# A change to a kernel

A Trainium2 kernel in raw Bass. Each change is traced through the code before it is run; then its result is given, and at the end why.

## The inputs

From the reference program:

~~~python
D_MODEL = 1024
BATCH = 1
SEQ = 2048
DEPTH = 1
GDN_HEAD_DIM = 128
GDN_WIDTH = D_MODEL // 2
GDN_HEADS = GDN_WIDTH // GDN_HEAD_DIM
GDN_CONV = 4
CHUNK = 64
SC_WIDTH = D_MODEL - GDN_WIDTH
SC_GROUPS = 8
SC_CONV = 3
MIX_WIDTH = GDN_WIDTH + SC_WIDTH
IN_COLS = 4 * GDN_WIDTH + 2 * GDN_HEADS + 3 * SC_WIDTH
N_MEM = 256
XATTN_HEADS = 4
XATTN_HEAD_DIM = D_MODEL // XATTN_HEADS
D_FF = ((8 * D_MODEL + 3 * 256 - 1) // (3 * 256)) * 256
EPS = 1e-6
kernel_name = "hybrid_gdn_shortconv_memxattn_block"
_drawn_inputs = setup_inputs
def setup_inputs(seed: int = 0) -> dict:
    key = jax.random.key(seed)
    ks = jax.random.split(key, 24)
    f32 = jnp.float32
    L = DEPTH
    def dense(k, fan_in, shape):
        return jax.random.normal(k, shape, f32) * (fan_in ** -0.5)
    def gain(k, n):
        return 1.0 + 0.02 * jax.random.normal(k, (L, n), f32)
    dt = jnp.exp(jax.random.uniform(ks[5], (L, GDN_HEADS), f32, np.log(1e-3), np.log(1e-1)))
    return {
        "x": jax.random.normal(ks[0], (BATCH, SEQ, D_MODEL), f32),
        "mem": jax.random.normal(ks[1], (BATCH, N_MEM, D_MODEL), f32),
        "norm_mix_g": gain(ks[2], D_MODEL),
        "w_in": dense(ks[3], D_MODEL, (L, D_MODEL, IN_COLS)),
        "conv_qkv_w": dense(ks[4], GDN_CONV, (L, GDN_CONV, 3 * GDN_WIDTH)),
        "a_log": jnp.log(jax.random.uniform(ks[6], (L, GDN_HEADS), f32, 1.0, 16.0)),
        "dt_bias": dt + jnp.log(-jnp.expm1(-dt)),
        "gdn_norm_g": gain(ks[7], GDN_HEAD_DIM),
        "conv_sc_w": dense(ks[8], SC_CONV, (L, SC_CONV, SC_WIDTH)),
        "sc_norm_g": gain(ks[9], SC_WIDTH),
        "w_out": dense(ks[10], MIX_WIDTH, (L, MIX_WIDTH, D_MODEL)),
        "norm_x_g": gain(ks[11], D_MODEL),
        "norm_mem_g": gain(ks[12], D_MODEL),
        "w_xq": dense(ks[13], D_MODEL, (L, D_MODEL, D_MODEL)),
        "w_xk": dense(ks[14], D_MODEL, (L, D_MODEL, D_MODEL)),
        "w_xv": dense(ks[15], D_MODEL, (L, D_MODEL, D_MODEL)),
        "w_xo": dense(ks[16], D_MODEL, (L, D_MODEL, D_MODEL)),
        "norm_ffn_g": gain(ks[17], D_MODEL),
        "w_gate": dense(ks[18], D_MODEL, (L, D_MODEL, D_FF)),
        "w_up": dense(ks[19], D_MODEL, (L, D_MODEL, D_FF)),
        "w_down": dense(ks[20], D_FF, (L, D_FF, D_MODEL)),
        "norm_final_g": 1.0 + 0.02 * jax.random.normal(ks[21], (D_MODEL,), f32),
    }
def setup_inputs(seed=0):
    import zlib
    import numpy as np
    out = dict(_drawn_inputs(seed))
    spreads = {}
    factors = {'gdn_norm_g': 7.845,
     'sc_norm_g': 4.825,
     'norm_x_g': 8.0,
     'norm_mem_g': 8.0,
     'norm_ffn_g': 4.748,
     'norm_final_g': 2.747}
    for name, (base, spread) in spreads.items():
        noise = np.random.default_rng([zlib.crc32(name.encode()), seed]).standard_normal(out[name].shape)
        drawn = base * np.exp(spread * noise) if base else spread * noise
        out[name] = __import__('jax').numpy.asarray(drawn.astype(out[name].dtype))
    for name, factor in factors.items():
        out[name] = (out[name] * factor).astype(out[name].dtype)
    return out
~~~

## The kernel

This version passes the check below. Parts that the changes do not touch are left out, as marked.

~~~python
import concourse.bass as bass
from concourse import mybir
from contextlib import ExitStack
f32 = mybir.dt.float32
f32r = mybir.dt.float32r
ACT = mybir.ActivationFunctionType
ALU = mybir.AluOpType
AX = mybir.AxisListType
P = 128
SEQ = 2048
D = 1024
KT = D // P
HALF = 1024
NHALF = SEQ // HALF
TT = HALF // P
CH = 512
NCH = HALF // CH
NH = 4
HD = 128
N_MEM = 256
# ... lines 21 to 25 left out
EPS = 1e-6
# ... lines 27 to 48 left out
GD = {n: i + 1 for i, n in enumerate(
    "copy a neg min bmin w1 wm eq mx rc l1 l2 l3 sp g b1 b2 gc gl fd nb nn".split())}
GATE_DVE = len(GD)
GATE_ACT = 6
CONV_OUT = [1 + g // 4 for g in range(6)]
CONV_OUT_PER = [2, 2, 1, 1]
# ... lines 55 to 69 left out
HALF_COMBINED = len(COMBINED) + 4 * (NF - 1)
PREP_RAW = ["raw_ready0", "raw_ready1", "prep_raw2", "prep_raw3"]
# ... lines 72 to 78 stand in the diff
                 g_mix, g_mem, g_x, g_ffn, g_fin, out):
    ctx = ExitStack()
    with ctx:
        cursor = [16512]
        def sb(name, shape, dt=f32, at=None):
            size = 4
            for s in shape[1:]:
                size *= s
            size = (size + 31) // 32 * 32
            if at is None:
                at = cursor[0]
                cursor[0] += size
            else:
                at, at_list = at[0], at
                at_list[0] += size
            assert at + size <= 229344, (name, at + size)
            return nc.alloc_sbuf_tensor_at(name, shape, dt, offset=at)
        def sem(name):
            return ctx.enter_context(nc.semaphore(name))
        ident = sb("ident", [P, P])
        ones = sb("ones", [P, P])
        three_halves = sb("three_halves", [P, 1])
        group_ones = sb("group_ones", [P, P])
        ones_r = sb("ones_r", [P, P], f32r)
        upto = sb("upto", [P, P])
# ... lines 104 to 119 left out
        G = {k: sb("gate_" + k, [P, TT, NH]) for k in
# ... lines 121 to 159 left out
        mix_even_hi = sb("mix_even_hi", [P, 2, HALF], f32r, at=[act_hi_at])
        mix_even_lo = sb("mix_even_lo", [P, 2, HALF], f32r, at=[act_hi_at + 8192])
        mix_one_hi = sb("mix_one_hi", [P, 2, HALF], f32r, at=[act_hi_at + 16384])
        mix_one_lo = sb("mix_one_lo", [P, 2, HALF], f32r, at=[act_hi_at + 24576])
# ... lines 164 to 169 left out
        sc_u = sb("sc_u", [P, 2 + HALF], at=z)
# ... lines 171 to 190 left out
        on = osq
        gc_rows = sb("gc_rows", [TT * NH, P], at=[z[0]])
        oo = sb("oo", [P, NH, P], at=z)
        zz = sb("zz", [P, 2, NH, P], at=z)
# ... lines 195 to 200 stand in the diff
        z = [cursor[0]]
# ... lines 202 to 228 left out
        PS = ctx.enter_context(nc.psum_tensor("PS", [P, 8, 512], f32))
# ... lines 230 to 235 left out
        S = {}
# ... lines 237 to 244 left out
        sems("ab_full0 ab_full1 ab_out abt_full gate_step_dve gate_step_act gate_gc_full")
        for b in range(4):
            sems(f"qkvz_full{b} qkvz_out{b}")
        sems("halo_in conv_step conv_ready halo_out stage_ready st_stored0 st_stored1")
        sems("gct_ready gc_stored ldg ld0 ld1 ldz0 ldz1 sq_ready sqh_ready sql_ready rln_ready rn_ready gu_ready diff_ready egb_ready relu_ready "
# ... lines 250 to 261 left out
        def bank(b, n=1):
            return PS[:, b:b + n, :] if n > 1 else PS[:, b, :]
        def flat(ap):
            return ap.rearrange("p a b -> p (a b)")
# ... lines 266 to 337 left out
        def prep_halves(item):
# ... lines 339 to 343 left out
            if kind == "v":
                cols = slice(2 * N_MEM, 3 * N_MEM)
# ... lines 346 to 368 left out
        def gate(name, m):
            return over_tokens(G[name][:, bass.ds(m, 1), :].rearrange("p n h -> p (n h)"))
# ... lines 371 to 384 left out
        def newtons(pool, half, which):
            for t in range(TT):
# ... lines 387 to 400 stand in the diff
            pool.wait_ge(S["dec_ready"], n + 1)
# ... lines 402 to 407 left out
            pool.tensor_tensor(dec[par][:, 1, :, :], dec[par][:, 1, :, :], over_heads(upto[:, :]),
                               ALU.mult).then_inc(S["decm_ready"], 1)
        def chunk_pool(pool, half, m, par, j, last, split_lo):
            n = half * TT + m
            n_u = unit(half, U_MIX + j * 3)
            def blocks(l):
# ... lines 414 to 416 left out
                elif l == 2:
# ... lines 418 to 427 left out
            for step in STEPS:
# ... lines 429 to 432 left out
                    blocks(int(step[1]) + 2)
# ... lines 434 to 440 stand in the diff
                    decays_pool(pool, n + 1, m + 1, 1 - par)
        def part_lo(pool, half, j, s, k):
            hi, lo = part[k]
            pool.wait_ge(S["w_hi_ready"], part_no(half, j, s, k) + 1)
            pool.tensor_tensor(lo[:, :], part_source(s, k), hi[:, :].bitcast(f32), ALU.subtract)\
                .then_inc(S["w_lo_ready"], 1)
        def down_lo(pool, half, j, s):
            for i in range(4):
                hi, lo = (down if i < 2 else mid)[s]
                src = (gu_raw if i < 2 else mid_raw)[s][i % 2]
                pool.wait_ge(S["w_hi_ready"], down_no(half, j, s, i) + 1)
                pool.tensor_tensor(lo[:, i % 2, :], src[:, :], hi[:, i % 2, :].bitcast(f32),
                                   ALU.subtract).then_inc(S["w_lo_ready"], 1)
        def gates_act(act, half):
            dve, own = S["gate_step_dve"], S["gate_step_act"]
            k = half * GATE_ACT
            d = half * GATE_DVE
            act.wait_ge(dve, d + GD["min"])
            act.activation(G["t1"][:, :, :], G["t1"][:, :, :], ACT.Exp).then_inc(own, 1)
            act.wait_ge(dve, d + GD["bmin"])
            act.activation(G["beta"][:, :, :], G["beta"][:, :, :], ACT.Exp).then_inc(own, 1)
            act.wait_ge(dve, d + GD["w1"])
            act.activation(G["t3"][:, :, :], G["t2"][:, :, :], ACT.Ln).then_inc(own, 1)
        def gates_act_late(act, half):
            dve, own = S["gate_step_dve"], S["gate_step_act"]
            d = half * GATE_DVE
            act.wait_ge(dve, d + GD["fd"])
            act.activation(G["egc"][:, :, :], G["gc"][:, :, :], ACT.Exp).then_inc(own, 1)
            act.activation(G["elast"][:, :, :], G["t0"][:, :, :], ACT.Exp).then_inc(own, 1)
            act.activation(G["fdec"][:, :, :], G["t1"][:, :, :], ACT.Exp).then_inc(own, 1)
        def silu_store(act, half, j, R, g):
            u, c = g // 2, g % 2
            act.wait_ge(S["conv_ready"], R * 6 + g + 1)
            act.wait_ge(S[f"st_stored{c}"], (R * 4 + g // 2) * 16)
            act.activation(stage[:, c, :], conv_acc[:, c, :], ACT.Silu)\
                .then_inc(S["stage_ready"], 1)
            act.wait_ge(S["stage_ready"], R * 8 + g + 1)
            store_stage(act, half, j, u, c)
        def store_stage(act, half, j, u, c):
            act.dma_start(qkvz_d[u, bass.ds(j, 1), :, bass.ds(half * HALF + c * CH, CH)]
                          .rearrange("n p c -> p (n c)"), stage[:, c, :])\
                .then_inc(S[f"st_stored{c}"], 16)
        def silu_z(act, half, j, R, g):
            c, b = g % 2, g % 4
            act.wait_ge(S[f"qkvz_full{b}"], R * 2 + g // 4 + 1)
            act.wait_ge(S[f"st_stored{c}"], (R * 4 + 3) * 16)
            act.activation(stage[:, c, :], bank(b), ACT.Silu).then_inc(S["stage_ready"], 1)
# ... lines 488 to 503 stand in the diff
                          gc_rows[:, :]).then_inc(S["gc_stored"], 16)
        def load_gc(act, half, m):
            act.dma_start(gcb[:, :, :].rearrange("p h t -> p (h t)"),
                          gc_d[bass.ds(half * TT + m, 1), :].broadcast_to([P, NH * P]))\
                .then_inc(S["ldg"], 16)
        def load_z(act, half, m, par):
            act.dma_start(zz[:, par, :, :], qkvz_d[3, :, :, bass.ds(half * HALF + m * P, P)]
# ... lines 511 to 515 left out
        def mix_source(i, k):
            if i == 1:
                return mix_third[:, :] if k == 0 else flat(sc_y[:, :, :])
# ... lines 519 to 521 left out
        def load_third(act, half):
            act.dma_start(mix_third[:, :], mix_d[NH + 2, :, bass.ds(half * HALF, HALF)])\
                .then_inc(S["mix_in0"], 16)
        def load_mix(act, half, kk):
            act.dma_start((mix_first if kk < 2 else mixraw)[:, kk % 2, :],
                          mix_d[(kk + KT // 2) % KT, :, bass.ds(half * HALF, HALF)])\
                .then_inc(S[f"mix_in{kk % 2}"], 16)
        def gc_loads(half, m):
# ... lines 530 to 544 stand in the diff
            if first:
                act.wait_ge(S["gc_full"], half + 1)
                act.wait_ge(S["diff_ready"], n + 1)
            else:
                act.wait_ge(S["ldg"], gc_loads(half, m))
                act.wait_ge(S["o_full"], n - 1)
            act.activation(hflat(ge[:, par, :, :]),
                           bank(7) if first else hflat(gcb[:, :, :]), ACT.Exp)\
                .then_inc(S["egb_ready"], 1)
        def relus(act, n, par, finished):
            act.wait_ge(S["diff_ready"], n + 1)
            act.wait_ge(S["am_ready"], finished * 6)
            act.wait_ge(S["o_full"], finished)
            for i, sign in enumerate((1.0, -1.0)):
                act.activation(hflat(dec[par][:, i, :, :]), hflat(diff[:, :, :]), ACT.Relu,
                               scale=sign).then_inc(S["relu_ready"], 1)
        def exp_decays(act, n, par):
# ... lines 562 to 571 stand in the diff
            act.activation(pair(rn[:, :, :, :]), pair(rn[:, :, :, :]), ACT.Exp, scale=-0.5)\
                .then_inc(S["rn_ready"], 1)
        def rms_estimate(act, n):
            act.wait_ge(S["ost_ready"], n + 1)
            act.activation(ost["l"][:, :], ost["t"][:, :], ACT.Ln).then_inc(S["oln_ready"], 1)
# ... lines 577 to 579 left out
        def store_o(act, half, m):
            act.wait_ge(S["oo_ready"], half * TT + m + 1)
            act.dma_start(mix_d[0:NH, :, bass.ds(half * HALF + m * P, P)]
# ... lines 583 to 586 left out
        def sc_rms(act, R, c, b=2):
            act.wait_ge(S["scn_full"], R * 2 + c + 1)
            act.activation(sc_acc[:, c, :], bank(b), ACT.Ln, bias=EPS, scale=1.0 / 64)\
# ... lines 590 to 593 left out
        def store_sc(act, half, j, c):
            act.wait_ge(S["scyn_ready"], (half * 4 + j) * 2 + c + 1)
            act.dma_start(mix_d[bass.ds(j + 4, 1), :, bass.ds(half * HALF + c * CH, CH)]
                          .rearrange("n p t -> p (n t)"), sc_y[:, c, :])\
# ... lines 598 to 612 stand in the diff
            for step in STEPS:
                l = int(step[1]) if step[0] in "yx" else 0
                if step == "gram":
# ... lines 616 to 619 left out
                    if not last:
                        act.wait_ge(S["vt_full"], n)
                        load_chunk(act, half, m + 1, 1 - par)
                        act.wait_ge(S["diff_ready"], n + 1)
                        act.wait_ge(S["egb_ready"], n + 1)
# ... lines 625 to 627 left out
                if step[0] == "y":
                    act.wait_ge(S["y_full"], n * 6 + l)
                    act.wait_ge(S["xy_full"], n * 6 + l - 1)
                    for e in range(2):
                        half_p = slice(e * 64, e * 64 + 64)
                        act.activation(Ym[half_p, :, half_p],
                                       bank(3)[half_p, 0:2 * P].rearrange("p (q c) -> p q c", q=2)
                                       [:, :, half_p], ACT.Copy).then_inc(S["ym_ready"], 1)
                    act.wait_ge(S["xt_full"], n * 6 + l)
                    act.activation(hflat(Tm[:, :, :]), bank(2 if l == 1 else 5)[:, 0:2 * P],
                                   ACT.Copy).then_inc(S["t_ready"], 1)
                if step == "y6" and not last:
                    ln_norms(act, n + 1)
                if par == 0 and step == "y2":
                    act.wait_ge(S["sc_full0"], R * 3 + 1)
                    act.wait_ge(S["sc_halo_out"], R)
                    act.activation(sc_u[:, 2:2 + CH], bank(0), ACT.Copy).then_inc(S["c_out"], 1)
                if par == 0 and step == "y6":
                    act.wait_ge(S["sc_full1"], R * 3 + 1)
                    act.activation(sc_u[:, 2 + CH:2 + 2 * CH], bank(1), ACT.Copy)\
# ... lines 648 to 681 left out
                if step == "w":
                    act.wait_ge(S["w_full"], n + 1)
                    act.wait_ge(S["vn_full"], n)
                    act.activation(hflat(wt[:, :, :]), bank(7), ACT.Copy).then_inc(S["wt_ready"], 1)
# ... lines 686 to 721 left out
        def prep_hi(act, item):
            act.wait_ge(S["pr_full"], PREP[item] + 1)
            src, hi, lo = prep_halves(item)
            if item[0] == "p":
                i = int(item[1:])
                act.wait_ge(S[f"pr_stored{i % 4}"], i // 4 * 16)
                act.activation(hi[:, 0:CH], src[:, 0:CH], ACT.Copy).then_inc(S["pr_hi"], 1)
            else:
                act.activation(hi, src, ACT.Copy).then_inc(S["pr_hi"], 1)
# ... lines 731 to 801 left out
        def group_hi(act, half, g):
            act.wait_ge(S[f"tr_full{g % 2}"], group_count(half, g) + 1)
            act.activation(group_halves(g)[0], group_out(g), ACT.Copy).then_inc(S["tr_hi"], 1)
        def part_hi(act, half, j, s, k, first=False):
# ... lines 806 to 816 left out
        def first_down_hi(act, half, k):
            if k == 1:
                act.wait_ge(S["raw_ready0"], down_loads(half, 0, 0) - 32)
                act.wait_ge(S["prod_full"], prods(half, NPAIR - 1, 1, 0))
                for i in range(2):
                    act.activation(down[0][0][:, i, :], gu_raw[0][i][:, :], ACT.Copy)                        .then_inc(S["w_hi_ready"], 1)
            if k == 3:
                act.wait_ge(S["raw_ready0"], down_loads(half, 0, 0))
                act.wait_ge(S["prod_full"], prods(half, NPAIR - 1, 1, 1))
                for i in range(2):
                    act.activation(mid[0][0][:, i, :], mid_raw[0][i][:, :], ACT.Copy)                        .then_inc(S["w_hi_ready"], 1)
        def down_hi(act, half, j, s):
# ... lines 829 to 831 left out
            for i in range(4):
                dst = (down if i < 2 else mid)[s][0]
                src = (gu_raw if i < 2 else mid_raw)[s][i % 2]
                act.activation(dst[:, i % 2, :], src[:, :], ACT.Copy).then_inc(S["w_hi_ready"], 1)
        def gate_up_act(act, half, j, s, following):
# ... lines 837 to 840 left out
            for k in range(SPLITS):
                if k == 1:
                    act.wait_ge(S["prod_full"], prods(half, j, s, 1))
                    act.wait_ge(S[f"a_stored{s}"], 32 * (half * NPAIR + j))
                    act.activation(copied[s][0][:, :], bank(1), ACT.Copy).then_inc(S["copied"], 1)
# ... lines 846 to 850 left out
        def gates_dve(dve, half, late):
# ... lines 852 to 858 stand in the diff
                if wait_act:
                    dve.wait_ge(sact, k + wait_act)
                op().then_inc(own, 1)
# ... lines 862 to 872 stand in the diff
                return
# ... lines 874 to 893 left out
            step("sp", lambda: dve.scalar_tensor_tensor(flat(g["t3"]), flat(g["t0"]), 0.0,
                                                        flat(g["t3"]), ALU.max, ALU.add))
            step("g", lambda: dve.tensor_tensor(g["g"], g["t3"], tile_nega, ALU.mult))
            step("b1", lambda: dve.tensor_scalar(g["beta"], g["beta"], 1.0, None, ALU.add), 2)
            step("b2", lambda: dve.reciprocal(g["beta"], g["beta"]))
        def conv_dve(dve, R, j, u, c, g, ci):
            b = g % 4
            dve.wait_ge(S[f"qkvz_out{b}"], CONV_OUT[g] + R * CONV_OUT_PER[b])
            dve.wait_ge(S["halo_in"], R * 3 + u + 1)
            dve.wait_ge(S["stage_ready"], R * 8 + g - 1 if g >= 2 else R * 8)
# ... lines 904 to 930 left out
        def normalise(dve, n, par):
# ... lines 932 to 938 left out
            dve.wait_ge(S["egb_ready"], n + 1)
# ... lines 940 to 975 left out
        def sc_tap(dve, R, j, c, i):
            w = scw[:, bass.ds(j, 1), i:i + 1].rearrange("p n k -> p (n k)")
# ... lines 978 to 999 left out
        def sc_normalise(dve, R, j, c):
            dve.wait_ge(S["scr_ready"], R * 2 + c + 1)
            dve.wait_ge(S[f"scy_ready{c}"], R + 1)
            dve.scalar_tensor_tensor(
# ... lines 1004 to 1012 stand in the diff
            A = dec[par]
            gram = bank(5, 2).rearrange("p b (h s t) -> p b h s t", h=2, s=2)
            two = lambda t: t.rearrange("p (b h) t -> p b h t", b=2)
            for step in STEPS:
                l = int(step[1]) if step[0] in "yx" else 0
                if step == "gram":
# ... lines 1019 to 1022 left out
                    dve.tensor_tensor(two(am0[:, :, :]), gram[:, :, :, 0, :], two(am0[:, :, :]),
                                      ALU.mult).then_inc(S["am0_ready"], 1)
                    dve.tensor_tensor(two(A[:, 0, :, :]), gram[:, :, :, 0, :], two(A[:, 0, :, :]),
                                      ALU.mult).then_inc(S["a_ready"], 1)
                if step == "a1t":
                    dve.wait_ge(S["vt_full"], n + 1)
                    dve.wait_ge(S["vn_full"], n)
                    dve.tensor_tensor(vb[:, :, :], r4(bank(3)), gate("beta", m), ALU.mult)\
                        .then_inc(S["vb_ready"], 1)
                    dve.wait_ge(S["a1t_full"], n + 1)
                    dve.tensor_tensor(Xm[:, :, :], over_heads(ident[:, :]), r4(bank(2)),
# ... lines 1034 to 1039 left out
                    elif not first:
# ... lines 1041 to 1078 left out
                if par == 1 and step == "x6":
                    sc_tap(dve, R, j, 1, 2)
                    dve.tensor_copy(sc_halo[:, bass.ds(j, 1), :].rearrange("p n k -> p (n k)"),
                                    sc_u[:, HALF:HALF + 2]).then_inc(S["sc_halo_out"], 1)
# ... lines 1083 to 1090 left out
                if step == "o":
# ... lines 1092 to 1099 left out
                    for hh in range(NH):
                        dve.scalar_tensor_tensor(
                            state[:, hh, :], state[:, hh, :],
                            G["elast"][:, bass.ds(m, 1), hh:hh + 1].rearrange("p n h -> p (n h)"),
                            r4(bank(3))[:, hh, :], ALU.mult, ALU.add).then_inc(S["s_ready"], 1)
# ... lines 1105 to 1113 left out
        def prep_lo(dve, item):
            src, hi, lo = prep_halves(item)
            if item[0] == "p":
# ... lines 1117 to 1119 left out
                dve.tensor_copy(hi[:, CH:D], src[:, CH:D]).then_inc(S["pr_lo"], 1)
            else:
                dve.wait_ge(S["pr_hi"], PREP[item] + 1)
                dve.tensor_tensor(lo, src, hi.bitcast(f32), ALU.subtract).then_inc(S["pr_lo"], 1)
# ... lines 1124 to 1148 left out
        def group_lo(dve, half, g):
            hi, lo = group_halves(g)
# ... lines 1151 to 1177 left out
        def weight_sums(dve, half, j, s, first=False):
            g, u = gu_raw[s]
            cols = [slice(0, CH), slice(CH, D)]
# ... lines 1181 to 1211 left out
        def gate_up_dve(dve, half, j, s, following):
# ... lines 1213 to 1215 left out
            for i in range(2):
                c = 2 * (1 - i)
                dve.wait_ge(S["silu_ready"], of_f(half, j, s, 2, 2 - i))
                dve.wait_ge(S["joined"], of_f(half, j, s, JOINS, (5, 7)[i]))
# ... lines 1220 to 1235 stand in the diff
            pe.wait_ge(S["on_ready"], n + 1)
            for hh in range(NH):
                last = nc.tensor.transpose(r4(bank(7))[:, hh, :], on[:, hh, :], ident[:, :])
            last.then_inc(S["ont_full"], 1)
        def sc_sums(pe, R, c, b=2):
# ... lines 1241 to 1244 left out
        def chunk_step_pe(pe, half, m, par, j, step, first, last):
            n = half * TT + m
# ... lines 1247 to 1259 stand in the diff
                for hh in range(NH):
                    t = nc.tensor.matmul(PS[:, 5 + hh // 2, (hh % 2) * 256:(hh % 2 + 1) * 256],
                                         kqn[:, hh, 0, :],
                                         kqn[:, hh, :, :].rearrange("p s t -> p (s t)"),
# ... lines 1264 to 1269 stand in the diff
            if step == "a1t":
                pe.wait_ge(S["am0_ready"], n + 1)
                pe.wait_ge(S["scln_ready"], R * 2 if par == 1 or first else R * 2 - 1)
                for hh in range(NH):
                    t = nc.tensor.transpose(r4(bank(2))[:, hh, :], am0[:, hh, :], ident[:, :])
                t.then_inc(S["a1t_full"], 1)
            if step[0] == "y":
# ... lines 1277 to 1291 left out
                elif l > 2:
                    pe.wait_ge(S["t_ready"], n * 6 + l - 1)
                for q in range(2):
                    t = nc.tensor.transpose(bank(2 if l == 1 else 5)[:, q * P:(q + 1) * P],
                                            Xe[:, q, :], ident[:, :])
# ... lines 1297 to 1562 left out
        def _(pool):
# ... lines 1564 to 1568 left out
            pool.memset(ones[:, :], 1.0).then_inc(made(), 1)
            pool.memset(three_halves[:, :], 1.5).then_inc(made(), 1)
            pool.memset(ident[:, :], 0.0).then_inc(made(), 1)
            pool.memset(group_ones[:, :], 0.0).then_inc(made(), 1)
            pool.memset(upto[:, :], 1.0).then_inc(made(), 1)
# ... lines 1574 to 1616 left out
            def att_lo(half, i):
                hi, lo = att_halves(i)
                pool.wait_ge(S["w_hi_ready"], unit(half, U_ATT) + i + 1)
                pool.tensor_tensor(lo, raw[i % 2][:, :], hi.bitcast(f32), ALU.subtract)\
# ... lines 1621 to 1626 left out
            pool.tensor_copy(ones_r[:, :], ones[:, :]).then_inc(made(), 1)
# ... lines 1628 to 1636 left out
            for half in range(NHALF):
                newtons(pool, half, 0)
                for u in range(2):
                    split_lo((unit(half, U_QKVZ + u), u, u))
# ... lines 1641 to 1647 stand in the diff
                    chunk_pool(pool, half, j * 2 + 1, 1, j, False, split_lo)
                    chunk_pool(pool, half, j * 2 + 2, 0, j + 1, False, split_lo)
                chunk_pool(pool, half, TT - 1, 1, 3, True, split_lo)
                for i in range(KT // 2):
                    for k in range(2):
                        hi = mix_rows(i)[0][:, k, :]
                        lo = mix_rows(i)[1][:, k, :]
                        pool.wait_ge(S["mix_hi_ready"], half * KT + 2 * i + k + 1)
                        pool.tensor_tensor(lo, mix_source(i, k), hi.bitcast(f32), ALU.subtract)\
# ... lines 1657 to 1674 left out
                with pool.Fori(0, NPAIR - 1) as j:
# ... lines 1676 to 1678 left out
                with pool.Fori(0, NPAIR // 2) as j:
# ... lines 1680 to 1684 left out
        def _(act):
# ... lines 1686 to 1693 left out
            def norm_stats(src, squares, par, no):
# ... lines 1695 to 1699 left out
                act.activation(stat["t"][:, par:par + 1], stat["ss"][:, par:par + 1], ACT.Identity,
                               bias=EPS / 2, scale=0.5 / D)
                act.activation(stat["l"][:, par:par + 1], stat["ss"][:, par:par + 1], ACT.Ln,
                               bias=EPS, scale=1.0 / D).then_inc(S["ln_ready"], 1)
# ... lines 1704 to 1706 left out
            def norm_hi(t, count, b=None):
                b = 4 + 2 * (t % 2) if b is None else b
                act.wait_ge(S[f"tr_full{t % 2}"], count + 1)
                act.activation(act_hi[:, :, t * P:(t + 1) * P],
                               bank(b, 2).rearrange("p b (k t) -> p (b k) t", k=4),
                               ACT.Copy).then_inc(S["tr_hi"], 1)
            def norm_act(half, which, ready):
                def hi(t):
# ... lines 1715 to 1748 left out
            for n in range(2 * KT):
                if RING <= n < RING + KT:
                    act.wait_ge(S["pr_full"], n - RING + 1)
                elif n >= RING + KT:
# ... lines 1753 to 1772 left out
            for half in range(NHALF):
# ... lines 1774 to 1779 left out
                for c in range(NCH):
                    act.wait_ge(S[f"ab_full{c}"], half + 1)
                    act.activation(ab_t[:, c * CH:(c + 1) * CH], PS[:, c, :], ACT.Copy)\
# ... lines 1783 to 1789 stand in the diff
                        for c in range(NCH):
                            g = u * 2 + c
                            b = g % 4
                            if u < 3:
# ... lines 1794 to 1797 left out
                                act.activation(conv_in[u % 2][:, 3 + c * CH:3 + (c + 1) * CH],
# ... lines 1799 to 1813 stand in the diff
                    chunk_act(act, half, j * 2 + 1, 1, j, False, False, split_hi)
# ... lines 1815 to 1870 left out
        def _(dve):
# ... lines 1872 to 1882 left out
            def row_add(t, rp, b=0):
                dve.wait_ge(S[f"row_full{t % 2}"], rp * 4 + t // 2 + 1)
                dve.wait_ge(S[f"row_out{t % 2}"], rp * 4)
                dve.tensor_tensor(h[:, t, :], h[:, t, :], flat(bank(b + 2 * (t % 2), 2)), ALU.add)\
# ... lines 1887 to 1909 left out
            dve.wait_ge(S["const_made"], CONSTS)
# ... lines 1911 to 1917 stand in the diff
                        ci = conv_in[u % 2]
                        dve.wait_ge(S["halo_out"], 3 * R + u - 1 if u >= 2 else 3 * R)
                        dve.tensor_copy(ci[:, 0:3], halo[:, bass.ds(j, 1), u, :]
# ... lines 1921 to 1923 left out
                            conv_dve(dve, R, j, u, c, g, ci)
# ... lines 1925 to 1931 stand in the diff
                    chunk_dve(dve, half, j * 2 + 1, 1, j, False, False)
# ... lines 1933 to 2015 left out
        def _(pe):
# ... lines 2017 to 2025 left out
            def transpose_tile(t, count, xn_count, b=None):
                b = 4 + 2 * (t % 2) if b is None else b
                pe.wait_ge(S["xn_ready"], xn_count + 1)
                pe.wait_ge(S[f"tr_lo{t % 2}"], count)
# ... lines 2030 to 2190 left out
            def out_weights(i):
# ... lines 2192 to 2197 left out
                for nh in range(2):
                    ns = slice(nh * CH, (nh + 1) * CH)
                    for e in range(2):
                        u = 2 * j + e
                        last = three(PS[:, b + nh, :], act_hi[:, u, ss], act_lo[:, u, ss],
# ... lines 2203 to 2213 left out
            for half in range(NHALF):
# ... lines 2215 to 2220 left out
                for c in range(NCH):
# ... lines 2222 to 2225 left out
                    for k in range(KT):
                        ks = slice(k * 8, k * 8 + P)
                        cs = slice(c * CH, (c + 1) * CH)
                        last = three(PS[:, c, :], wab_hi[:, ks], wab_lo[:, ks],
# ... lines 2230 to 2232 left out
                for t in range(TT):
# ... lines 2234 to 2240 stand in the diff
                        pe.wait_ge(S["w_lo_ready"], n + 1)
                        for c in range(NCH):
                            g = u * 2 + c
                            b = g % 4
                            if g >= 4:
                                pe.wait_ge(S[f"qkvz_out{b}"], CONV_OUT[g - 4] + R * CONV_OUT_PER[b])
                            else:
# ... lines 2248 to 2263 stand in the diff
                    done = par * CHUNK_SLICES
                    for step, fill in zip(STEPS, FILL_FIRST if first else FILL_LAST if last else FILL):
                        chunk_step_pe(pe, half, m, par, j, step, first, last)
                        for s in range(done, done + fill):
                            u, c, k = s // (NCH * KT), s // KT % NCH, s % KT
                            if k == 0:
# ... lines 2270 to 2273 left out
                                elif u == 1:
# ... lines 2275 to 2277 left out
                            product = col_slice(PS[:, c, :], u, c, k)
# ... lines 2279 to 2287 stand in the diff
                    chunk_pe(j * 2 + 2, 0, j + 1, False, False)
# ... lines 2289 to 2295 left out
                for i in range(KT // 2):
                    hi = [mix_rows(i)[0][:, k, :] for k in (0, 1)]
                    lo = [mix_rows(i)[1][:, k, :] for k in (0, 1)]
                    final = i == KT // 2 - 1
# ... lines 2300 to 2309 left out
                    if final:
# ... lines 2311 to 2313 left out
                    row_pass(half, half * ROW_PASSES + i, n_u, [2 * i % 4, 2 * i % 4 + 1], hi, lo,
                             ready, 1 if final else None,
                             (lambda: att_scores(pe, half, 0, 0)) if final else None,
# ... lines 2317 to 2332 left out
def _units(inputs):
# ... lines 2334 to 2343 left out
    first = 4 * width + 2 * NH
    b, c, hh = (columns(w["w_in"], first + i * width, 4) for i in range(3))
# ... lines 2346 to 2387 left out
~~~

## The check

Each version is built for the chip and then run in the instruction-level simulator with its race detector on. The run must end, and the outputs must be finite and agree with the reference within bounds. A version can fail by a data race, a semaphore race, a deadlock, NaN or inf, wrong values, a read of memory that it has not written, or a refusal by the build. The simulator fills memory that was never written with NaN and refuses most reads of bytes that still belong to an earlier tile. The race detector takes semaphore waits and drains, with what follows from them, as order. Queue order serves between TensorE's matmuls and transposes, except in the row-tile case below; on another engine it does not order a compute instruction's write after an earlier compute instruction's read, whatever the distance. It also counts as data races, when nothing orders them, two engines on one PSUM bank and 32-partition quadrant, reads included; two matmuls from different row tiles of one tiling mode into one bank and quadrant; and two Pool instructions in which different Q7 cores both read or both write the same 16 partitions, the cores being counted from each operand's start partition. A wait on an engine's compute instruction covers its earlier compute instructions. Most reads of SBUF or PSUM bytes last written under another tensor's name are refused, padding included.

## Change 1, to the kernel above

~~~diff
--- before.py
+++ after.py
@@ -72,7 +72,7 @@
 STEPS = ["load", "start", "gram", "a1t"] + [f"{x}{l}" for l in range(1, LEVELS) for x in "yx"] + list("wvo")
 FILL = [0, 0, 2, 2] + [2, 1] * 6 + [2, 0, 0]
 FILL_LAST = [0, 0, 3, 3] + [2, 1] * 6 + [0, 0, 0]
-FILL_FIRST = [5, 3, 0, 0] + [1, 1] * 6 + [2, 1, 1]
+FILL_FIRST = [0, 8, 0, 0] + [1, 1] * 6 + [2, 1, 1]
 CHUNK_SLICES = 3 * NCH * KT // 2
 assert sum(FILL) == sum(FILL_FIRST) == CHUNK_SLICES
 def block_kernel(nc, x, mem, w_units, w_ab, conv_w, sc_w, a_log, dt_bias, gdn_g, sc_g,
@@ -195,6 +195,7 @@
         rn = sb("rn", [P, 2, NH, P], at=z)
         sq_hi = sb("sq_hi", [P, 2, NH, P], f32r, at=[slot3_lo])
         sq_lo = sb("sq_lo", [P, 2, NH, P], f32r, at=z)
+        sq_first = sb("sq_first", [P, 2, NH, P], f32r, at=[229344 - 4096])
         ost = {k: sb("ost_" + k, [P, NH], at=z) for k in ("ss", "t", "l", "y", "u", "v", "w", "r")}
         mixraw = xn
         pp = sb("pp", [P, 2, 2, N_MEM], at=[raw_at + 8192])
@@ -387,14 +388,14 @@
                 newton(pool, norm_no(half, which, t), t % 2)
         def hflat(t):
             return t.rearrange("p h t -> p (h t)")
-        def squares_lo(pool, n):
+        def squares_lo(pool, n, hi):
             pool.wait_ge(S["sqh_ready"], n + 1)
             pool.wait_ge(S["nrm_full"], n)
             for a in range(2):
                 for hh in range(0, NH, 2):
                     last = pool.tensor_tensor(hflat(sq_lo[:, a, hh:hh + 2, :]),
                                               hflat(rn[:, a, hh:hh + 2, :]),
-                                              hflat(sq_hi[:, a, hh:hh + 2, :]).bitcast(f32),
+                                              hflat(hi[:, a, hh:hh + 2, :]).bitcast(f32),
                                               ALU.subtract)
             last.then_inc(S["sql_ready"], 1)
         def decays_pool(pool, n, m, par):
@@ -434,7 +435,7 @@
                 if step == "y3":
                     split_lo((n_u + 2, 2, 2) if par == 0 else (n_u + 4, 1, 1), 4)
                 if step == "y4" and not last:
-                    squares_lo(pool, n + 1)
+                    squares_lo(pool, n + 1, sq_hi)
                 if step == "y6" and par == 0:
                     split_lo((n_u + 3, 0, 0), 4)
                 if step == "x6" and not last:
@@ -488,16 +489,21 @@
             act.wait_ge(S["stage_ready"], R * 8 + g + 1)
             store_stage(act, half, j, 3, c)
         def load_chunk(act, half, m, par):
+            load_qk(act, half, m, par)
+            load_v(act, half, m, par)
+        def load_qk(act, half, m, par):
             cols = bass.ds(half * HALF + m * P, P)
             for i in range(2):
                 act.dma_start(qk[:, par, i, :, :],
                               qkvz_d[i, :, :, cols].rearrange("h p t -> p h t"))\
                     .then_inc(S[f"ld{par}"], 16)
+        def load_v(act, half, m, par):
+            cols = bass.ds(half * HALF + m * P, P)
             act.dma_start(vv[:, par, :, :], qkvz_d[2, :, :, cols].rearrange("h p t -> p h t"))\
                 .then_inc(S[f"ld{par}"], 16)
         def store_gc(act, half):
             act.wait_ge(S["gate_gc_full"], half * 2 + 2)
-            act.activation(gc_rows[:, :], PS[0:TT * NH, 7, 64:64 + P], ACT.Copy)\
+            act.activation(gc_rows[:, :], PS[0:TT * NH, 4, 0:P], ACT.Copy)\
                 .then_inc(S["gct_ready"], 1)
             act.wait_ge(S["gct_ready"], half + 1)
             act.dma_start(gc_d[bass.ds(half * TT, TT), :].rearrange("m (h t) -> (m h) t", h=NH),
@@ -530,15 +536,16 @@
             return (half * (TT - 1) + m) * 16
         def pair(t):
             return t.rearrange("p a h t -> p a (h t)")
-        def squares(act, half, m, par):
+        def squares(act, half, m, par, first=False):
             n = half * TT + m
-            act.wait_ge(S[f"ld{par}"], (n - par) * 24 + 48)
+            act.wait_ge(S[f"ld{par}"], (n - par) * 24 + (32 if first else 48))
             act.wait_ge(S["kqn_ready"], n * 2)
             act.activation(pair(rn[:, :, :, :]), pair(qk[:, par, :, :, :]), ACT.Square)\
                 .then_inc(S["sq_ready"], 1)
             act.wait_ge(S["sq_ready"], n + 1)
             act.wait_ge(S["nrm_full"], n)
-            act.activation(pair(sq_hi[:, :, :, :]), pair(rn[:, :, :, :]), ACT.Copy)\
+            act.activation(pair((sq_first if first else sq_hi)[:, :, :, :]), pair(rn[:, :, :, :]),
+                           ACT.Copy)\
                 .then_inc(S["sqh_ready"], 1)
         def exp_gc(act, half, m, par, first):
             n = half * TT + m
@@ -562,10 +569,10 @@
             act.wait_ge(S["relu_ready"], n * 2 + 2)
             act.activation(pair(dec[par][:, :, :, :]), pair(dec[par][:, :, :, :]), ACT.Exp,
                            scale=-1.0).then_inc(S["dec_ready"], 1)
-        def ln_norms(act, n):
+        def ln_norms(act, n, b=6):
             act.wait_ge(S["nrm_full"], n + 1)
             act.wait_ge(S["sql_ready"], n + 1)
-            act.activation(pair(rn[:, :, :, :]), bank(6, 2), ACT.Ln, bias=EPS)\
+            act.activation(pair(rn[:, :, :, :]), bank(b, 2), ACT.Ln, bias=EPS)\
                 .then_inc(S["rln_ready"], 1)
         def exp_norms(act, n):
             act.wait_ge(S["rln_ready"], n + 1)
@@ -598,15 +605,14 @@
                 .then_inc(S["y_stored"], 16)
         def start_act(act, half):
             n = half * TT
-            load_chunk(act, half, 0, 0)
+            ln_norms(act, n, 5)
+            exp_decays(act, n, 0)
+            exp_norms(act, n)
+            exp_gc(act, half, 0, 0, True)
+            gates_act_late(act, half)
+            for c in range(2):
+                act.wait_ge(S[f"st_stored{c}"], (half + 1) * NH * 4 * 16)
             load_z(act, half, 0, 0)
-            store_gc(act, half)
-            squares(act, half, 0, 0)
-            exp_gc(act, half, 0, 0, True)
-            relus(act, n, 0, n)
-            ln_norms(act, n)
-            exp_norms(act, n)
-            exp_decays(act, n, 0)
         def chunk_act(act, half, m, par, j, first, last, split_hi):
             n = half * TT + m
             R = half * 4 + j
@@ -852,7 +858,7 @@
             own, sact = S["gate_step_dve"], S["gate_step_act"]
             d = half * GATE_DVE
             k = half * GATE_ACT
-            count = [GD["b2"] if late else 0]
+            count = [(0, GD["b2"], GD["fd"])[late]]
             def step(name, op, wait_act=0):
                 if count[0]:
                     dve.wait_ge(own, d + count[0])
@@ -862,11 +868,13 @@
                 count[0] += 1
                 assert GD.get(name, count[0]) == count[0], (name, count[0])
             g = {k: v[:, :, :] for k, v in G.items()}
-            if late:
+            if late == 1:
                 dve.wait_ge(S["gate_gc_full"], half * 2 + 1)
                 step("gc", lambda: dve.tensor_copy(flat(g["gc"]), PS[:, 7, 0:TT * NH]))
                 step("gl", lambda: dve.tensor_copy(flat(g["t0"]), PS[:, 7, TT * NH:2 * TT * NH]))
                 step("fd", lambda: dve.tensor_tensor(g["t1"], g["t0"], g["gc"], ALU.subtract))
+                return
+            if late == 2:
                 step("nb", lambda: dve.tensor_tensor(g["nbeg"], g["beta"], g["egc"], ALU.mult), 6)
                 step("nn", lambda: dve.tensor_scalar(g["nbeg"], g["nbeg"], -1.0, None, ALU.mult))
                 assert count[0] == GATE_DVE
@@ -1004,9 +1012,11 @@
                 sc_y[:, c, :], sc_y[:, c, :], scg[:, bass.ds(j, 1), :].rearrange("p n k -> p (n k)"),
                 sc_acc[:, c, :], ALU.mult, ALU.mult).then_inc(S["scyn_ready"], 1)
         def start_dve(dve, half):
+            gates_dve(dve, half, 1)
             triangle_g(dve, 0, 0, half * TT)
             differences(dve, half, 0, 0, True)
             normalise(dve, half * TT, 0)
+            gates_dve(dve, half, 2)
         def chunk_dve(dve, half, m, par, j, first, last):
             n = half * TT + m
             R = half * 4 + j
@@ -1220,16 +1230,15 @@
                 dve.tensor_tensor(copied[s][c][:, :], copied[s][c][:, :],
                                   copied[s][c + 1][:, :], ALU.mult).then_inc(S["a_made"], 1)
         def sums_gc(pe, half, par):
-            pe.wait_ge(S["gct_ready"], half + 1)
             pe.wait_ge(S["gu_ready"], half + 1)
             nc.tensor.matmul(bank(7), ones[:, :], hflat(ge[:, par, :, :]), start=True, stop=True)\
                 .then_inc(S["gc_full"], 1)
-        def sums_norm(pe, n):
+        def sums_norm(pe, n, hi=sq_hi, b=6):
             pe.wait_ge(S["sql_ready"], n + 1)
             for i in range(2):
-                nc.tensor.matmul(bank(6 + i), ones_r[:, :], hflat(sq_hi[:, i, :, :]),
+                nc.tensor.matmul(bank(b + i), ones_r[:, :], hflat(hi[:, i, :, :]),
                                  start=True, stop=False)
-                last = nc.tensor.matmul(bank(6 + i), ones_r[:, :], hflat(sq_lo[:, i, :, :]),
+                last = nc.tensor.matmul(bank(b + i), ones_r[:, :], hflat(sq_lo[:, i, :, :]),
                                         start=False, stop=True)
             last.then_inc(S["nrm_full"], 1)
         def transpose_o(pe, n):
@@ -1247,13 +1256,13 @@
             R = half * 4 + j
             l = int(step[1]) if step[0] in "yx" else 0
             if step == "start" and first:
-                sums_gc(pe, half, 0)
                 pe.wait_ge(S["diff_ready"], n + 1)
-                pe.wait_ge(S["egb_ready"], n + 1)
-                sums_norm(pe, n)
+                sums_norm(pe, n, sq_first, 5)
             if step == "gram":
                 pe.wait_ge(S["kqn_ready"], n * 2 + 2)
                 pe.wait_ge(S["wt_ready"], n)
+                if first:
+                    pe.wait_ge(S["egb_ready"], n + 1)
                 for hh in range(NH):
                     t = nc.tensor.transpose(r4(bank(7))[:, hh, :], kqn[:, hh, 0, :], ident[:, :])
                 t.then_inc(S["kt_full"], 1)
@@ -1264,6 +1273,10 @@
                                          start=True, stop=True)
                 t.then_inc(S["gram_full"], 1)
                 pe.wait_ge(S["s_ready"], n * 4)
+                if first:
+                    pe.wait_ge(S["stage_ready"], (half + 1) * NH * 8)
+                    for b in (2, 3):
+                        pe.wait_ge(S[f"qkvz_out{b}"], (half + 1) * NH * CONV_OUT_PER[b])
                 for hh in range(NH):
                     t = nc.tensor.transpose(r4(bank(3))[:, hh, :], vv[:, par, hh, :], ident[:, :])
                 t.then_inc(S["vt_full"], 1)
@@ -1641,7 +1654,7 @@
                 with pool.Fori(0, NH) as j:
                     for u in range(4):
                         split_lo((unit(half, U_QKVZ + j * 4 + u + 2), (u + 2) % 4, u % 2))
-                squares_lo(pool, half * TT)
+                squares_lo(pool, half * TT, sq_first)
                 decays_pool(pool, half * TT, 0, 0)
                 chunk_pool(pool, half, 0, 0, 0, False, split_lo)
                 with pool.Fori(0, 3) as j:
@@ -1783,7 +1796,7 @@
                         .then_inc(S["ab_out"], 1)
                 gates_act(act, half)
                 act.preload_act_table_set("silu_and_others")
-                with act.Fori(0, NH) as j:
+                def qkvz_act(j, final):
                     R = half * NH + j
                     for u in range(4):
                         split_hi(nth_load(half, L_QKVZ + j * 2 + u // 2 + 1, u % 2), (u + 2) % 4, u % 2)
@@ -1799,15 +1812,25 @@
                                                bank(b), ACT.Copy).then_inc(S[f"qkvz_out{b}"], 1)
                                 if g > 0:
                                     silu_store(act, half, j, R, g - 1)
+                                if final and g == 5:
+                                    act.wait_ge(S["st_stored0"], (R * 4 + 2) * 16)
+                                    load_qk(act, half, 0, 0)
                             else:
                                 if c == 0:
                                     silu_store(act, half, j, R, g - 1)
+                                    if final:
+                                        squares(act, half, 0, 0, True)
+                                        act.wait_ge(S["st_stored0"], (R * 4 + 3) * 16)
+                                        load_v(act, half, 0, 0)
+                                elif final:
+                                    store_gc(act, half)
+                                    relus(act, half * TT, 0, half * TT)
                                 silu_z(act, half, j, R, g)
+                with act.Fori(0, NH - 1) as j:
+                    qkvz_act(j, False)
+                qkvz_act(NH - 1, True)
                 act.preload_act_table_set("natural_log_exp_and_others")
-                gates_act_late(act, half)
                 act.wait_ge(S["halo_out"], (half + 1) * NH * 3)
-                act.wait_ge(S["st_stored0"], (half + 1) * NH * 4 * 16)
-                act.wait_ge(S["st_stored1"], (half + 1) * NH * 4 * 16)
                 start_act(act, half)
                 chunk_act(act, half, 0, 0, 0, True, False, split_hi)
                 with act.Fori(0, 3) as j:
@@ -1911,7 +1934,7 @@
             for half in range(NHALF):
                 dve.wait_ge(S["gain_in"], (half * 4 + 2) * 16)
                 norm_dve(half, 0, None)
-                gates_dve(dve, half, False)
+                gates_dve(dve, half, 0)
                 with dve.Fori(0, NH) as j:
                     R = half * NH + j
                     for u in range(3):
@@ -1925,7 +1948,6 @@
                         dve.tensor_copy(halo[:, bass.ds(j, 1), u, :]
                                         .rearrange("p n k -> p (n k)"), ci[:, HALF:HALF + 3])\
                             .then_inc(S["halo_out"], 1)
-                gates_dve(dve, half, True)
                 start_dve(dve, half)
                 chunk_dve(dve, half, 0, 0, 0, True, False)
                 with dve.Fori(0, 3) as j:
@@ -2234,7 +2256,18 @@
                     last = nc.tensor.transpose(PS[:, 6 + t // 4, t % 4 * P:(t % 4 + 1) * P],
                                                ab_t[:, t * P:(t + 1) * P], ident[:, :])
                 last.then_inc(S["abt_full"], 1)
-                with pe.Fori(0, NH) as j:
+                def gc_sums():
+                    nc.tensor.matmul(PS[:, 7, 0:TT * NH], upto[:, :], flat(G["g"][:, :, :]),
+                                     start=True, stop=True)
+                    nc.tensor.matmul(PS[:, 7, TT * NH:2 * TT * NH], ones[:, :],
+                                     flat(G["g"][:, :, :]), start=True, stop=True)\
+                        .then_inc(S["gate_gc_full"], 1)
+                def gc_broadcast():
+                    pe.wait_ge(S["gate_step_dve"], half * GATE_DVE + GD["gl"])
+                    nc.tensor.transpose(PS[0:TT * NH, 4, 0:P], flat(G["gc"][:, :, :]),
+                                        ident[:, :]).then_inc(S["gate_gc_full"], 1)
+                    sums_gc(pe, half, 0)
+                def qkvz_pe(j, final):
                     R = half * NH + j
                     for u in range(4):
                         n = unit(half, U_QKVZ + j * 4 + u)
@@ -2248,16 +2281,17 @@
                                 pe.wait_ge(S["stage_ready"], R * 8)
                                 pe.wait_ge(S[f"qkvz_out{b}"], R * CONV_OUT_PER[b])
                             for k in range(KT):
+                                if final and g == 7 and k == KT // 2:
+                                    gc_broadcast()
                                 last = col_slice(PS[:, b, :], u, c, k)
                             last.then_inc(S[f"qkvz_full{b}"], 1)
-                pe.wait_ge(S["stage_ready"], (half + 1) * NH * 8)
-                for b in range(4):
+                with pe.Fori(0, NH - 1) as j:
+                    qkvz_pe(j, False)
+                pe.wait_ge(S["gate_step_dve"], half * GATE_DVE + GD["g"])
+                gc_sums()
+                qkvz_pe(NH - 1, True)
+                for b in range(2):
                     pe.wait_ge(S[f"qkvz_out{b}"], (half + 1) * NH * CONV_OUT_PER[b])
-                pe.wait_ge(S["gate_step_dve"], half * GATE_DVE + GD["g"])
-                nc.tensor.matmul(PS[:, 7, 0:TT * NH], upto[:, :], flat(G["g"][:, :, :]),
-                                 start=True, stop=True)
-                nc.tensor.matmul(PS[:, 7, TT * NH:2 * TT * NH], ones[:, :], flat(G["g"][:, :, :]),
-                                 start=True, stop=True).then_inc(S["gate_gc_full"], 1)
                 def chunk_pe(m, par, j, first, last):
                     R = half * 4 + j
                     n_u = unit(half, U_MIX + j * 3)
@@ -2279,9 +2313,6 @@
                             if k == KT - 1:
                                 product.then_inc(S[f"sc_full{c}"], 1)
                         done += fill
-                pe.wait_ge(S["gate_step_dve"], half * GATE_DVE + GD["gl"])
-                nc.tensor.transpose(PS[0:TT * NH, 7, 64:64 + P], flat(G["gc"][:, :, :]), ident[:, :])\
-                    .then_inc(S["gate_gc_full"], 1)
                 chunk_pe(0, 0, 0, True, False)
                 with pe.Fori(0, 3) as j:
                     chunk_pe(j * 2 + 1, 1, j, False, False)
~~~

### Trace

1. The diff, hunk by hunk.
 - `FILL_FIRST`: 5+3 becomes 0+8.
 - `sq_first`: 4096 bytes per partition at 229344-4096.
 - `squares_lo`: takes its hi tensor as an argument.
 - `load_chunk`: split into `load_qk` (two DMAs) and `load_v` (one), all on `ld{par}`.
 - `store_gc`: reads bank 4 instead of bank 7.
 - `squares(first)`: waits for 32 rather than 48 on `ld0` and writes `sq_first`.
 - `ln_norms`: takes a bank; the first chunk uses 5 and 6.
 - `start_act`: reordered; loads, squares and relus leave it.
 - `gates_dve`: late part split into 1 (gc, gl, fd) and 2 (nb, nn), both in `start_dve`.
 - `sums_gc`: loses its `gct_ready` wait. `sums_norm`: gets tensor and bank.
 - PE "start" and "gram": waits move; `stage_ready` and `qkvz_out2/3` now stand before the `vv` transposes.
 - ACT and PE qkvz loops: last head peeled; PE gets `gc_sums` and `gc_broadcast`.

2. `FILL_FIRST`: 8 + 12 + 2+1+1 = 24, and `CHUNK_SLICES` = 3*2*8/2 = 24. The assert holds. The eight slices go to bank 0, and the PE has waited `qkvz_out0` and `qkvz_out1` to (half+1)*4*2 beforehand, which covers both conv copies per head.

3. `sq_first`: 2*4*128*4 = 4096 bytes, ending at exactly 229344, so the assert passes. Is something else live there? The overlays that might reach the top are left out. ACT writes it under its own name before the Pool and PE read it, through `sqh_ready` and `sql_ready`.

4. Gate sequence. Can the PE stall at `gc_broadcast` for ever? At g = 7, k = 4 it waits for `GD["gl"]`. The DVE reaches gl after conv g = 5 of the last head, which needs `qkvz_full1`, `stage_ready` R*8+4 and a gate sum. The sum is issued by `gc_sums` before the peeled head. ACT reaches the copies of g = 5 and the silu of g = 3 without the PE's g = 7. `sums_gc` then waits `gu_ready`, given by `triangle_g`, which follows fd on the DVE. ACT meanwhile does `squares`, `load_v`, silu of g = 6, then `store_gc` and `relus`, whose `diff_ready` follows `gc_full`. The PE does not wait on ACT there. No cycle is found.
 Counts: part 1 starts at `GD["b2"]`, part 2 at `GD["fd"]`. nb waits `gate_step_act` at 6, reached by `gates_act_late`, which itself waits only fd. These agree.

5. Banks.
 - Bank 7: the whole-bank `sums_gc` follows the gl wait, so both DVE copies are done. `exp_gc` reads after `gc_full` and `diff_ready`, so it is apart from the DVE's read. The kt transposes into bank 7 wait `egb_ready`.
 - Bank 4: `store_gc` reads it after the transpose. The next chunk writes follow `egb_ready`, and a wait on an ACT compute instruction covers its earlier compute instructions, so losing `gct_ready` is harmless.
 - Banks 5 and 6: written by `sums_norm`, read by `ln_norms`; gram overwrites them after `kqn_ready`, downstream of `rn_ready`.
 - Bank 3: g = 7 is paused at k = 4 while matmuls go to 7 and 4. The Trainium skill's PSUM page says a first matmul clears bits only in its own bank, so the partial sum survives. The vt transposes wait `stage_ready` (half+1)*32, which covers the last silu.

6. Stores before loads. At g = 5 of the peeled head, `silu_store(4)` has already waited `st_stored0` at (R*4+2)*16 before issuing the third store, so the q and k stores of c = 0 are complete. The chunk's columns 0..127 of the half lie in c = 0. At g = 6 the wait for (R*4+3)*16 covers the v store; the z store is not yet issued. DRAM order is good for both.

7. The loads themselves. For n = 0, `load_qk` gives 32 on `ld0`, `load_v` a further 16. `squares(..., True)` waits `(n - par) * 24 + 32` = 32. It is issued before `load_v`, so the count is unambiguous. For half 1, n = 8: base 192 = 4*48, wait 224. The q/k reads are ordered.

8. Who waits for v? The consumer is the PE: `nc.tensor.transpose(r4(bank(3))[:, hh, :], vv[:, par, hh, :], ident[:, :])`. Formerly `squares` waited 48, all three DMAs, and the chain `sqh_ready` → `sql_ready` → `nrm_full` → `rn_ready` → `kqn_ready` carried that to the PE. Now the chain carries 32.
 The PE's printed waits in its "start" and "gram" steps before the transpose are `diff_ready`, `sql_ready`, `kqn_ready`, `wt_ready`, `egb_ready`, `s_ready`, `stage_ready` and `qkvz_out2/3`. None is `ld0`.
 ACT after `load_v` waits `gate_gc_full`, `gct_ready`, `diff_ready`, `qkvz_full`, `st_stored`, `halo_out`, `nrm_full` and others. None is `ld0`. The st_stored waits in `start_act` count stores, and they stand behind `exp_gc`, whose `egb_ready` releases the PE.

9. Could queue order serve instead? ACT issues `load_v` before the z silu and z stores. The Trainium skill's DMA page says completion is not FIFO per issuing engine and that the author's ordering is the completion semaphore. So issue order alone does not show that `load_v` has landed. `egb_ready` covers ACT's instructions, not landing of a DMA it issued.
 A DVE wait on `ld0` at 48 inside `normalise` would carry through `kqn_ready`; some of its lines are left out. Nothing printed of it calls for one. The waits at the head of a PE fill slice are also partly left out; those slices use weights and activations.

10. Remaining places. `squares_lo` on the Pool follows the split loop, whose hi parts ACT issues before g = 6 of the last head. `rn` is rewritten by `ln_norms` only after `sql_ready`. Relu, Square and Copy on ACT under the silu set are allowed operands. `qk`, `rn` and `dec` are now written while conv work runs; their addresses are left out, so overlap cannot be judged.

11. Weighing. Deadlock, bank and count checks close. What stays open is the first chunk of each half: the DMA writing `vv[:, 0]` and the PE's transpose of it have no wait between them in the printed code, on any schedule. Even if the data lands early in simulated time, the detector asks for a semaphore order. The forecast is a data race on `vv`, unless a left-out line waits for `ld0` at 48.

Verdict before the run: it fails with a data race (chance of passing: 27 in 100).

### Result

The version failed with a data race.

~~~text
RaceCondition: Single-core race (core 0)
READ(vv_141) without proper synchronization with prior op WRITE(vv_141) that updates ld0 to 48, but this READ only waited on ld0 >= 32. The prior op is SDMA packets on HWDGE queue of Activation (qActDynamicHW) engines 0,1,2,3,4,5,6,7,8,9,10,11,12,13,14,15 (#48 on engine 0).
Prior Instruction I-3252 : ACT DMACopy wait:S[st_stored0]>=240 out=[dt.float32@vv_141_set:[[1024, 128], [128, 4], [1, 128]]] in=[dt.float32@qkvz_d_set+2097152:[[2048, 128], [262144, 4], [1, 128]]] queue=qActDynamicHW mode=Copy oob_is_err=True cce_op=AluOpType.bypass single_packet=False ant_dge_precooked=True  update:S[ld0]+=16
Current Instruction I-11462 :  PE Matmult wait:S[qkvz_out3]>=4 out=[dt.float32@PS_set+1536:[[4096, 128], [1, 128]]] in=[dt.float32@ident_49_set:[[128, 128], [1, 128]], dt.float32@vv_141_set:[[1024, 128], [1, 128]]] start_tensor_calc=True stop_tensor_calc=True is_transpose=True tile_size=(128, 128) tile_position=(0, 0) 
~~~

## Trying a fix

Step 8 found this: I-3252 is `load_v`, raising `ld0` to 48, while I-11462, PE's `vv` transpose, inherits only `squares`' 32. PE needs the full count, `n * 24 + 48`, in the first `gram`; waiting there leaves ACT's early squares unblocked. Other chunks keep 48 through `squares`.

~~~diff
--- before.py
+++ after.py
@@ -1275,4 +1275,5 @@
                 pe.wait_ge(S["s_ready"], n * 4)
                 if first:
+                    pe.wait_ge(S["ld0"], n * 24 + 48)
                     pe.wait_ge(S["stage_ready"], (half + 1) * NH * 8)
                     for b in (2, 3):
~~~

The PE waits for 48 in half 0 and 240 in half 1, so the whole v load precedes the transpose. The next loads on `ld0` follow a later `vt_full` wait and cannot blur the count; `load_v` needs nothing from this PE step, so no cycle arises. The remaining risk is a hidden fault: `gates_act_late` and part 2 of `gates_dve` now run later, and left-out readers of `fdec` or `nbeg` may have relied on the old order. Chance of passing: 69 in 100.

The patched version failed with a data race.

~~~text
RaceCondition: Single-core race (core 0)
WRITE(vb_152) without proper synchronization with prior op READ(stage_117) that updates st_stored1 to 256, but this WRITE only waited on st_stored1 >= 240. The prior op is SDMA packets on HWDGE queue of Activation (qActDynamicHW) engines 0,1,2,3,4,5,6,7,8,9,10,11,12,13,14,15 (#51 on engine 0).
Prior Instruction I-3271 : ACT DMACopy wait:S[stage_ready]>=32 out=[dt.float32@qkvz_d_set+3932672:[[2048, 128], [1, 512]]] in=[dt.float32@stage_117_set+512:[[1024, 128], [1, 512]]] queue=qActDynamicHW mode=Copy oob_is_err=True cce_op=AluOpType.bypass single_packet=False ant_dge_precooked=True  update:S[st_stored1]+=16
[cut]
~~~

### A second try, on top of the first

The first fault is gone: the `vv` race no longer shows, and one behind it does. The message, cut before its current instruction, has a write of `vb` not ordered after I-3271's read of `stage`, so the two share bytes. I-3271 is head 3's last z store; it raises `st_stored1` to 256, against 240 waited for. Change 1 moved ACT's waits for `(half + 1) * NH * 4 * 16` from before `start_act` to just before `load_z`, behind the instructions whose semaphores release DVE and PE. A repair must order both last z stores before the chunk's writes. Waiting before `exp_gc` does so: `normalise` waits for `egb_ready`, and `vb` is written later on DVE; PE's `gram` waits for it too. A wait beside `vb` alone might leave neighbours over `stage[:, 0]` open, if left-out lines write there early.

~~~diff
--- before.py
+++ after.py
@@ -609,8 +609,8 @@
             exp_decays(act, n, 0)
             exp_norms(act, n)
+            for c in range(2):
+                act.wait_ge(S[f"st_stored{c}"], (half + 1) * NH * 4 * 16)
             exp_gc(act, half, 0, 0, True)
             gates_act_late(act, half)
-            for c in range(2):
-                act.wait_ge(S[f"st_stored{c}"], (half + 1) * NH * 4 * 16)
             load_z(act, half, 0, 0)
         def chunk_act(act, half, m, par, j, first, last, split_hi):
~~~

`egb_ready` now carries 256 on both store semaphores, 512 in half 1, to DVE before `vb` and to PE before `gram`. The stores were issued earlier by ACT itself, so the wait cannot close a cycle, and `load_z` keeps its order. The open risk is another hidden race: `gates_act_late` still follows `exp_gc`, so a left-out Pool reader of `fdec` may lack order, and overlays used before `egb_ready` cannot be judged. Chance of passing: 70 in 100.

The patched version passed the check.

The pass confirms the `ld0` wait and the moved `st_stored` waits together. The `ld0` wait ran without the move in the first try, where the `vv` race no longer showed but the `vb` race did; the move was not run without the `ld0` wait. Nothing was run on a chip. The patch cures both faults, but adds some order: `exp_gc` and `gates_act_late` now stand behind the last z stores, an overlap given up. DVE waits directly before the `vb` write were another place. The neighbours over `stage[:, 0]` were a guess at left-out lines.

## Why change 1 failed

A DMA's data is ordered by its full count; an earlier value does not show that it has landed. The Trainium skill's DMA page says so, and that completion is not FIFO per issuing engine, so a chip would be exposed too. The old wait for 48 in `squares` protected the `vv` read.

Bytes that a store still reads need order behind the store's completion, as its own count gives, before a compute engine writes them, under any name. ACT's waits ahead of `start_act` gave the later `vb` write that order, through the first chunk's chain.

The trace in hindsight. The forecast was right, and by the right cause. Steps 7 and 8 decided it: the wait of 32, with no `ld0` wait among the PE's printed ones. Step 9's doubt about left-out lines of `normalise` is settled by "only waited on ld0 >= 32".

Step 11 left only the `vv` read open. The run after the first try showed a second race. Step 8 looked at the `st_stored` waits in `start_act`, but only as possible cover for the load, not for what they had protected when they stood before it. Steps 3 and 10 left overlays open on unprinted lines; the second message shows one that neither step named, that `vb` lies over part of `stage`.

Step 1 is false in one detail, "loads, squares and relus leave it": `load_z` stays in `start_act`, at its end. Step 4's "The PE does not wait on ACT there" holds for the ACT work it names, `squares` to `relus`; through the DVE the PE depends on ACT's earlier copies and silus, which the step lists. Its finding of no cycle stands, since the patched version keeps that order and passed.

To carry over. When a change splits a group of DMAs that share one semaphore and lowers a wait to the first part's count, list every consumer of the remaining part and check that each has, directly or through a chain, a wait for the full count. When it moves a wait later, do the same for everything released in between, writes to memory that shares the bytes included.
